# A change to a kernel

A Trainium2 kernel in Tile. Each change is traced through the code before it is run; then its result is given, and at the end why.

## The inputs

From the reference program:

~~~python
D_MODEL = 1024
BATCH = 1
SEQ = 256
DEPTH = 1
CHUNK = 64
D_MIX = 2 * D_MODEL
SSD_WIDTH = D_MIX // 2
SSD_HEAD_DIM = 64
SSD_HEADS = SSD_WIDTH // SSD_HEAD_DIM
SSD_GROUPS = 2
SSD_HPG = SSD_HEADS // SSD_GROUPS
SSD_STATE = 128
SSD_CONV = 4
SSD_CONV_CH = SSD_WIDTH + 2 * SSD_GROUPS * SSD_STATE
SC_WIDTH = D_MIX - SSD_WIDTH
SC_GROUP_DIM = 64
SC_GROUPS = SC_WIDTH // SC_GROUP_DIM
SC_CONV = 3
IN_COLS = SSD_WIDTH + SSD_CONV_CH + SSD_HEADS + 3 * SC_WIDTH
N_EXPERT_GROUPS = 4
EXPERTS_PER_GROUP = 8
N_EXPERTS = N_EXPERT_GROUPS * EXPERTS_PER_GROUP
TOP_K_IN_GROUP = 2
D_FF_EXPERT = D_MODEL // 2
EXPERT_BLOCK = 128
EPS = 1e-6
D_MIX_2 = D_MODEL
D_LRU = D_MIX_2 // 2
LRU_BLOCKS = 8
LRU_BLOCK = D_LRU // LRU_BLOCKS
CONV_WIDTH = 4
LRU_C = 8.0
GLA_HEADS = 4
GLA_DV = (D_MIX_2 - D_LRU) // GLA_HEADS
GLA_DK = GLA_DV // 2
GLA_K = GLA_HEADS * GLA_DK
GLA_V = GLA_HEADS * GLA_DV
GATE_RANK = 16
GATE_TAU = 16.0
D_FF = ((8 * D_MODEL // 3 + 255) // 256) * 256
def setup_inputs(seed=0):
    out = dict(first_inputs(seed))
    for name, value in second_inputs(seed + 1).items():
        if name != "x":
            out[name + "_2"] = value
    return out
def setup_inputs(seed=0):
    import zlib
    import numpy as np
    out = dict(_drawn_inputs(seed))
    spreads = {}
    factors = {'norm1_2': 2.931,
     'lru_ba_2': 42.729,
     'lru_bi_2': 33.63,
     'gla_b_alpha_2': 8.0,
     'gla_norm_2': 6.733,
     'norm2_2': 4.272,
     'final_norm_2': 7.755,
     'conv_b_2': 4.27}
    for name, (base, spread) in spreads.items():
        noise = np.random.default_rng([zlib.crc32(name.encode()), seed]).standard_normal(out[name].shape)
        drawn = base * np.exp(spread * noise) if base else spread * noise
        out[name] = __import__('jax').numpy.asarray(drawn.astype(out[name].dtype))
    for name, factor in factors.items():
        out[name] = (out[name] * factor).astype(out[name].dtype)
    return out
~~~

## The kernel

This version passes the check below. Parts that the changes do not touch are left out, as marked.

~~~python
from collections import deque
from contextlib import ExitStack
import concourse.bass as bass
import concourse.tile as tile
from concourse import mybir
from concourse._compat import with_exitstack
F32 = mybir.dt.float32
F32R = mybir.dt.float32r
I32 = mybir.dt.int32
BF16 = mybir.dt.bfloat16
AF = mybir.ActivationFunctionType
ALU = mybir.AluOpType
AX = mybir.AxisListType
PSUM = bass.MemoryType.PSUM
D = 1024
T = 256
NE = 32
CAP = 32
EPS = 1e-6
# ... lines 20 to 35 left out
def kernel_body(ctx: ExitStack, tc: tile.TileContext, *aps, dbg=None, stage=9):
    nc = tc.nc
    A = dict(zip(_INS, aps))
    out = aps[len(_INS)]
    V, S, P, G = nc.vector, nc.scalar, nc.tensor, nc.gpsimd
# ... lines 41 to 43 left out
    const = ctx.enter_context(tc.tile_pool(name="const", bufs=1, reuse_waits="tile"))
    ring = ctx.enter_context(tc.tile_pool(name="ring", bufs=RING))
    split = ctx.enter_context(tc.tile_pool(name="split", bufs=1, reuse_waits="tile"))
    big = ctx.enter_context(tc.tile_pool(name="big", bufs=1, reuse_waits="tile"))
    ctx.enter_context(tc.manual_schedule())
    small = ctx.enter_context(tc.tile_pool(name="small", bufs=2))
    pa = ctx.enter_context(ExitStack())
    work = pa.enter_context(tc.tile_pool(name="pa", bufs=1, reuse_waits="tile"))
    x_in = A["x"].rearrange("o (a p) d -> p (o a) d", p=128)
    h = big.tile([128, 2, D], F32, name="h")
# ... lines 54 to 56 left out
    G.iota(iot, pattern=[[1, 128]], base=0, channel_multiplier=-1)
    ident = const.tile([128, 128], F32, name="ident")
    V.tensor_scalar(ident, iot, 0.0, None, op0=ALU.is_equal)
    identb = const.tile([128, 128], BF16, name="identb")
    V.tensor_scalar(identb, iot, 0.0, None, op0=ALU.is_equal)
    after = const.tile([128, 128], BF16, name="after")
    V.tensor_scalar(after, iot, 0.0, -1.0e30, op0=ALU.is_lt, op1=ALU.mult)
    strict = const.tile([128, 128], F32, name="strict")
    V.tensor_scalar(strict, iot, 0.0, None, op0=ALU.is_gt)
# ... lines 66 to 68 left out
    def gain_rows(nm, eng=None):
        t = big.tile([128, D], F32, name="gain", tag="gain", bufs=2)
        ap = A[nm]
        (eng or nc.sync).dma_start(t, bass.AP(tensor=ap.tensor, offset=ap.offset, ap=[[0, 128], [1, D]]))
# ... lines 73 to 90 left out
    c_gn = r2.add(vec("gla_norm_2"), 1)
# ... lines 92 to 97 left out
    def more_raw(pool, n):
        raws.update(i=0, pool=pool, n=n)
# ... lines 100 to 103 left out
            return ring.tile(shape, F32, name="raw", tag="raw")
# ... lines 105 to 111 left out
    def raw_rows(ap, k0, n=4):
        t = raw_tile([128, 4, D])
# ... lines 114 to 133 left out
    G.iota(wfirst, pattern=[[-1, NE]], base=NE, channel_multiplier=0, allow_small_or_imprecise_dtypes=True)
    slots = const.tile([128, 128], F32, name="slots")
    G.iota(slots, pattern=[[1, 128]], base=-FAR, channel_multiplier=0, allow_small_or_imprecise_dtypes=True)
    fold = const.tile([64, 32], F32, name="fold")
    cols1 = const.tile([128, 128], F32, name="cols1")
    cols2 = const.tile([128, 128], F32, name="cols2")
# ... lines 140 to 153 left out
    def rsqrt_of(v, y, tmp, steps=3):
        V.tensor_scalar(tmp.bitcast(I32), v.bitcast(I32), 1, None, op0=ALU.logical_shift_right)
        V.tensor_scalar(y.bitcast(I32), tmp.bitcast(I32), -1.0, MAGIC, op0=ALU.mult, op1=ALU.add)
        for _ in range(steps):
            V.scalar_tensor_tensor(tmp, y, -0.5, y, op0=ALU.mult, op1=ALU.mult)
            V.tensor_tensor(tmp, tmp, v, op=ALU.mult)
            V.scalar_tensor_tensor(y, tmp, 1.5, y, op0=ALU.add, op1=ALU.mult)
    def token_rstd(src, scratch):
# ... lines 162 to 166 left out
        V.tensor_scalar(v, ss, 1.0 / D, EPS, op0=ALU.mult, op1=ALU.add)
        y = small.tile([128, 2], F32, name="y")
        tmp = small.tile([128, 2], F32, name="tmp")
        rsqrt_of(v, y, tmp)
# ... lines 171 to 177 left out
        V.tensor_scalar(t.bitcast(I32), v.bitcast(I32), 1, None, op0=ALU.logical_shift_right)
# ... lines 179 to 185 left out
    def to_channels(src, tiles, hi, lo):
        for a, n, _ in HALF:
# ... lines 188 to 192 left out
            S.activation(hi[:, ks, ts], pt, AF.Copy)
            V.tensor_tensor(lo[:, ks, ts], pt, hi[:, ks, ts].bitcast(F32), op=ALU.subtract)
# ... lines 195 to 197 left out
    def across_mm(dg, dst, p):
        P.matmul(p, ones, dg.rearrange("p a b -> p (a b)"), start=True, stop=True)
        S.activation(dst, p, AF.Copy)
    lo_on = [V]
    def hilo(src, shape, bufs=4):
        hi = split.tile([128, 1024], F32R, name="hi", tag="hi", bufs=bufs)
        lo = split.tile([128, 1024], F32R, name="lo", tag="lo", bufs=bufs)
        n = shape[0] * shape[1]
        hv = hi[:, :n].rearrange("p (a b) -> p a b", a=shape[0])
        lv = lo[:, :n].rearrange("p (a b) -> p a b", a=shape[0])
        S.activation(hv, src, AF.Copy)
        lo_on[0].tensor_tensor(lv, src, hv.bitcast(F32), op=ALU.subtract)
# ... lines 210 to 216 left out
    def at(i, f, *args):
        due.setdefault(i, []).append((f, args))
    def later(n, f, *args):
        at(cur[0] + n, f, *args)
    pre = {}
    def at_pre(i, f, *args):
        pre.setdefault(i, []).append((f, args))
    def later_pre(n, f, *args):
        at_pre(cur[0] + n, f, *args)
    def run_units(units, ahead=2, ready=(), pool=lambda i: False):
        n = len(units)
        ready = list(ready)
        while len(ready) < min(ahead, n):
            ready.append(units[len(ready)][0]())
        prev = None
        for i in range(n):
            cur[0] = i
            lo_on[0] = G if pool(i + ahead) else V
            if len(ready) <= i + ahead < n:
                ready.append(units[i + ahead][0]())
            for f, args in pre.pop(i, []):
                f(*args)
            res = units[i][1](ready[i])
            ready[i] = None
            if prev:
                prev()
            for f, args in due.pop(i, []):
                f(*args)
            prev = (lambda f=units[i][2], r=res: f(r)) if units[i][2] else None
        lo_on[0] = V
        cur[0] = n
        if prev:
            prev()
        while due or pre:
            cur[0] = min([*due, *pre])
            for f, args in pre.pop(cur[0], []) + due.pop(cur[0], []):
                f(*args)
# ... lines 254 to 258 left out
        S.activation(u, u, AF.Exp, scale=-1.0)
        for f in log1p_steps(u, dst):
            f()
    def conv_taps(dst, o, w, n):
        S.activation(dst, o, AF.Copy, scale=w(n - 1))
# ... lines 264 to 266 left out
    wg, wu, wd = A["w_gate"][0], A["w_up"][0], A["w_down"][0]
    EW = {}
    eloads = deque((e, m) for e in range(NE) for m in "gud")
    def load_expert():
        if eloads:
            e, m = eloads.popleft()
            if m == "d":
                EW[e, m] = raw_rows(wd[e], 0)
            else:
                t = raw_tile([128, 8, 512])
                nc.sync.dma_start(t, (wg if m == "g" else wu)[e].rearrange("(k p) c -> p k c", p=128))
                EW[e, m] = t
            if not eloads:
                more_raw(None, 0)
        elif skip:
            skip.pop()
        else:
            load_next2()
# ... lines 285 to 291 stand in the diff
            loads2.append((("fo", c // 2), 0))
    loads2.append((("fo", 5), 0))
    def load_next2():
        if loads2:
            nm, c0 = loads2.popleft()
            if nm[0] == "wo":
                R2[nm] = raw_rows(wo2, 4 * nm[1])
            elif nm[0] == "fo":
                R2[nm] = raw_rows(wfo, 4 * nm[1], min(4, NF - 4 * nm[1]))
            elif nm[0] == "fi":
                t = R2[nm] = raw_tile([128, 8, 2, 256])
                for i in range(2):
                    c0 = i * 128 * NF + nm[1] * 256
                    nc.sync.dma_start(t[:, :, i, :], wfi[:, c0:c0 + 256].rearrange("(k p) c -> p k c", p=128))
            else:
                R2[nm] = raw_cols("w_in_2", c0)
    def piece_split(e, j):
        return hilo(EW[e, "g" if j < 4 else "u"][:, 2 * (j % 4):2 * (j % 4) + 2, :], (2, 512))
    wo = A["w_out"][0]
# ... lines 311 to 317 left out
    pend = deque([("bc", 2048), ("xs0", 1024), ("xs1", 1536),
                  ("c0", 3600), ("v0", 4624), ("b0", 2576), ("c1", 4112), ("v1", 5136), ("b1", 3088),
                  ("z0", 0), ("z1", 512), (2, None), (3, None), (0, None), (1, None)])
    def load_next():
        if pend:
            nm, c0 = pend.popleft()
            R[nm] = raw_cols("w_in", c0, 4 if nm == "bc" else 1) if c0 is not None else raw_rows(wo, 4 * nm)
# ... lines 325 to 328 left out
    with ExitStack() as pp:
        psp = pp.enter_context(tc.tile_pool(name="psA0", bufs=1, space=PSUM, reuse_waits="tile"))
        xn = work.tile([128, 2, D], F32, name="xn", tag="xdt")
        norm_rows(xn, h, gmix)
        to_channels([xn[:, a, :] for a in range(2)], lambda a, n: psp.tile([128, 4, 128], F32, name="tp", tag="tp", bufs=4), hnh, hnl)
    ps = psum_a.enter_context(tc.tile_pool(name="psA", bufs=1, space=PSUM, reuse_waits="tile"))
    sums = ps.tile([64, T], F32, name="sums")
    def col_unit(src, c0, after, m=128):
        def sp():
            return hilo(src()[:, :, c0:c0 + m], (8, m))
        def mm(w):
            o = ps.tile([128, T], F32, name="mm", tag="mm", bufs=3)
            for k in range(8):
                mm3(o[:m], w[0][:, k, :], w[1][:, k, :], hnh[:, k, :], hnl[:, k, :], k == 0, k == 7)
            return o
        return sp, mm, after
# ... lines 345 to 355 left out
    def turned(dst_shape, rows):
        n = rows.shape[0]
        pt = ps.tile(dst_shape, F32, name="tp", tag="tp")
# ... lines 359 to 361 left out
    def turned_back(tok, n):
        pt = ps.tile([16, T], F32, name="tp", tag="tp")
# ... lines 364 to 368 left out
    def dt_a():
        S.activation(nega, alog, AF.Exp)
        V.tensor_copy(ts32[0], turned([128, 2, 16], dtx))
        later(1, dt_b)
    def dt_b():
        softplus_parts(ts32[0], ts32[1], ts32[2])
        later(1, dt_c)
    def dt_c():
# ... lines 377 to 379 left out
        later(1, dt_d)
    def dt_d():
# ... lines 382 to 385 left out
        later(1, dt_e)
    def dt_e():
        S.activation(ach[0:16, :], ac, AF.Copy)
        V.tensor_tensor(ach[32:48, :], ac, ach[0:16, :].bitcast(F32), op=ALU.subtract)
# ... lines 390 to 393 left out
    def turn_rows(rows, cols, r0, n):
        tr = ps.tile([128, 128], F32, name="tp", tag="tp")
        P.transpose(tr[:, :n], rows[r0:r0 + n, :], ident[r0:r0 + n, r0:r0 + n])
        V.tensor_copy(cols[:, r0:r0 + n], tr[:, :n])
    def after_xbc(dst, t):
        def f(o):
            acc = work.tile([128, T], F32, name="cacc", bufs=2)
            conv_taps(acc, o, lambda j: cols1[:, c_cw + 12 * j + t:c_cw + 12 * j + t + 1], 4)
            later(1, lambda: S.activation(dst, acc, AF.Silu, bias=cols1[:, c_cb + t:c_cb + t + 1]))
            if t == 11 or t in (3, 7):
                load_next()
        return f
    cb = work.tile([128, 2, 384], F32, name="cb")
    def do_cb(g):
        p = ps.tile([128, 384], F32, name="tp", tag="tp")
        P.matmul(p[:, 0:256], bc[:, g, 0:128], bc[:, 2 + g, :], start=True, stop=True)
        P.matmul(p[:, 256:384], bc[:, g, 128:256], bc[:, 2 + g, 128:256], start=True, stop=True)
        S.activation(cb[:, g, :], p, AF.Copy)
    xdt = {}
    def do_xdt(j):
        if j == 0:
            xdt["t"] = work.tile([128, 2, D], F32, name="xdt", tag="xdt")
        p = ps.tile([128, 2, 128], F32, name="tp", tag="tp")
# ... lines 417 to 423 left out
    def do_decay(j):
        e = work.tile([128, 2, 384], F32, name="ed", bufs=3)
        for i in range(2):
            hd = 2 * j + i
            p = ps.tile([128, 384], F32, name="acb", tag="acb", bufs=2)
            sl = sel[:, hd:hd + 1].to_broadcast([64, 128])
# ... lines 430 to 433 left out
            for b, r in enumerate((2, 4, 3)):
                s = slice(b * 128, (b + 1) * 128)
                S.activation(e[:, i, s], p[:, s], AF.Exp, bias=tmaj[:, r, hd:hd + 1])
# ... lines 437 to 447 left out
    def do_ysq(j):
# ... lines 449 to 455 left out
        later(1, sm)
    def after_z(j):
        def f(o):
            z = work.tile([128, T], F32, name="cacc", bufs=2)
            S.activation(z, o, AF.Silu)
            V.tensor_tensor(xs[:, j, :], xs[:, j, :], z, op=ALU.mult)
            later(1, do_ysq, j)
            if j % 4 == 3:
                load_next()
        return f
    sst = {}
    def rows_rstd(src, n, c, key):
        v = work.tile([16, T], F32, name="rr" + key)
        sst[key] = v
        S.activation(v[:n], src, AF.Copy, scale=1.0 / c)
        def mid():
            V.tensor_scalar(ts32[0][:, :, :n], turned([128, 2, 16], v[:n])[:, :, :n], EPS, None, op0=ALU.add)
            rsqrt_of(ts32[0][:, :, :n], ts32[1][:, :, :n], ts32[2][:, :, :n])
        def end():
            S.activation(v[:n], turned_back(ts32[1], n)[:n], AF.Copy)
        later(1, mid)
        later(2, end)
    def do_ssd_scale(g):
        p = ps.tile([128, T], F32, name="tp", tag="tp")
# ... lines 480 to 483 left out
    def make_selb():
        sst["selb"] = selb = work.tile([16, D], F32, name="selb", tag="bc")
        G.tensor_copy(selb.rearrange("p (h c) -> p h c", h=16),
# ... lines 487 to 496 left out
    def after_c(j):
        def f(o):
            if j % 4 == 0:
                scc["t"] = work.tile([128, 4, T], F32, name="scc", tag="scc")
            S.activation(scc["t"][:, j % 4, :], o, AF.Copy)
            if j % 4 == 3:
                load_next()
        return f
    def after_v(j):
        def f(o):
            u = scc["t"][:, j % 4, :]
            V.tensor_tensor(u, u, o, op=ALU.mult)
            later(1, conv_taps, sc[:, j, :], u,
                  lambda i: cols1[:, c_scw + 8 * i + j:c_scw + 8 * i + j + 1], 3)
            if j % 4 == 3:
                load_next()
        return f
    def after_b(j):
        def f(o):
            V.tensor_tensor(sc[:, j, :], sc[:, j, :], o, op=ALU.mult)
            later(1, do_scsq, j)
            if j % 4 == 3:
                load_next()
        return f
    def do_scsq(j):
# ... lines 522 to 527 left out
        later(1, sm)
# ... lines 529 to 531 left out
    units = [col_unit(src("bc"), t * 128, after_xbc(bc[:, t, :], 8 + t)) for t in range(4)]
    units.append(col_unit(lambda: wdt, 0, after_dt, m=16))
    units += [col_unit(src(f"xs{t // 4}"), (t % 4) * 128, after_xbc(xs[:, t, :], t)) for t in range(8)]
# ... lines 535 to 561 left out
    def split_rows(m, g):
        if g == 0:
            yhi[m] = work.tile([128, 8, T], F32R, name="yhi", tag=("hnh", "xdt")[m])
            if m == 0:
                lo = work.tile([128, 8, T], F32R, name="ylo", tag="hnl")
# ... lines 567 to 573 left out
    def row_unit(k, i):
        def sp():
            return hilo(R[k // 4][:, k % 4:k % 4 + 1, :], (1, D))
        def mm(w):
# ... lines 578 to 618 left out
        G.tensor_tensor(gains[2], gains[2], gains[1], op=ALU.mult)
# ... lines 620 to 627 left out
    mx = mx_stack.enter_context(tc.tile_pool(name="mx", bufs=1, reuse_waits="tile"))
# ... lines 629 to 636 left out
    L = ps.tile([128, 2, 36], F32, name="L", tag="acb", bufs=2)
# ... lines 638 to 643 left out
            pt = ps.tile([128, 4, 128], F32, name="tp", tag=("mm", "tp", "mm", "yp")[2 * a + n], bufs=(3, 1, 3, 1)[2 * a + n])
# ... lines 645 to 694 left out
    og, o1, o2 = t1(4, "og"), t1(NE, "o1"), t1(NE, "o2")
    el, At = t1(NE, "el"), t1(NE, "At")
    gl = L[:, :, 0:4]
# ... lines 698 to 731 left out
        V.tensor_scalar(g1, d, 1.0, None, op0=ALU.add)
        V.tensor_tensor(g1, g1, gw, op=ALU.mult)
        V.reciprocal(g1, g1)
        V.tensor_tensor(g2, g1, d, op=ALU.mult)
# ... lines 736 to 740 left out
    with ExitStack() as pp:
# ... lines 742 to 767 left out
        V.tensor_tensor(ex, gl, bcl(mg, 4), op=ALU.subtract)
        V.tensor_tensor(d, m2, m1, op=ALU.subtract)
        HS = {}
        def gather(g, hf):
# ... lines 772 to 785 left out
            S.activation(xv[:, :, :, 0:32], src, AF.Copy)
            V.tensor_tensor(xv[:, :, :, 32:64], src, xv[:, :, :, 0:32].bitcast(F32), op=ALU.subtract)
        P1, PY = {}, {}
        def piece(e, j):
            x0 = 64 * (e % 4)
            def mm(w):
# ... lines 792 to 800 left out
            return (lambda: piece_split(e, j)), mm, None
        def evac(e, i):
            t = mx.tile([64, 512], F32, name=f"p1s{i}")
            S.activation(t, P1[e, i], AF.Copy)
            P1[e, i] = t
        def turn(e):
# ... lines 807 to 811 left out
            sg = mx.tile([128, 4, 32], F32, name="sg", bufs=1)
            S.activation(sg, p[:, :, 0:32], AF.Silu)
            HS[e] = mx.tile([128, 4, 32], F32, name="hs", bufs=1)
            V.tensor_tensor(HS[e], sg, p[:, :, 32:64], op=ALU.mult)
# ... lines 816 to 825 left out
        def y_out(g):
            yh = split.tile([128, D], F32R, name="hi", tag="hi", bufs=4)
            yl = split.tile([128, D], F32R, name="lo", tag="lo", bufs=4)
            gs = CT[g][1]
            for n in range(2):
                ns = slice(n * 512, (n + 1) * 512)
                S.activation(yh[:, ns], PY[g][n], AF.Copy, scale=gs)
                V.scalar_tensor_tensor(yl[:, ns], PY[g][n], gs, yh[:, ns].bitcast(F32), op0=ALU.mult, op1=ALU.subtract)
            ysb[g] = yh, yl
        def combine(g, a, after=None):
# ... lines 836 to 843 left out
        def overflow():
            mr_stack.close()
            over = nc.values_load(cmax[0:1, 0:1], min_val=0, max_val=T)
            with tc.If(over > CAP), ExitStack() as ov:
                op_ = ov.enter_context(tc.tile_pool(name="ov", bufs=1))
                ow = ov.enter_context(tc.tile_pool(name="ow", bufs=2))
                def block(e, base):
# ... lines 851 to 870 left out
                    for nm, w in (("og", wg), ("ou", wu)):
# ... lines 872 to 880 left out
                    sg = op_.tile([128, 512], F32, name="osg")
                    S.activation(sg, pgu[0], AF.Silu)
                    V.tensor_tensor(sg, sg, pgu[1], op=ALU.mult)
                    p = ps.tile([128, 4, 128], F32, name="gp", tag="gp")
                    for f in range(4):
                        P.transpose(p[:, f, :], sg[:, f * 128:(f + 1) * 128], ident)
                    ht = op_.tile([128, 4, 128], F32, name="oht")
                    V.tensor_copy(ht, p)
                    y = op_.tile([128, D], F32, name="oy")
# ... lines 890 to 914 left out
        X2, early2 = {}, []
        def pools2():
            hn = ctx.enter_context(tc.tile_pool(name="hn", bufs=1, side="right", reuse_waits="tile"))
            X2["pool"] = ExitStack()
            xc = X2["pool"].enter_context(tc.tile_pool(name="xc", bufs=1, side="right", reuse_waits="tile"))
            X2["hi"], X2["lo"] = [hn.tile([128, 8, T], F32R, name=f"hn{i}") for i in "hl"]
            X2["g"], X2["x"] = [xc.tile([128, 2, D], F32, name=n) for n in ("g2", "xn2")]
            X2["sh"], X2["sg"] = [small.tile([128, 2, 2], F32, name=f"s{i}") for i in "hg"]
        def start2(a, n, ns):
            (V if a else G).tensor_tensor(X2["x"][:, a, ns], h[:, a, ns], gains[2][:, ns], op=ALU.mult)
            if not a:
                S.activation(X2["g"][:, a, ns], h[:, a, ns], AF.Square, accum_out=X2["sh"][:, a, n:n + 1])
        def split2(n):
            for _ in range(n):
                early2.append(hilo(*([(wz2, (8, 16))] + [(R2["kq"][:, :, 256 + j * 128:384 + j * 128], (8, 128))
                                                         for j in range(2)])[len(early2)]))
# ... lines 931 to 933 left out
        ps = pp.enter_context(tc.tile_pool(name="psE", bufs=1, space=PSUM, reuse_waits="tile"))
# ... lines 935 to 944 left out
        for e in range(NE):
            b = 8 * (e + 1)
            at(b - 4, evac, e, 0)
            at(b, evac, e, 1)
# ... lines 949 to 960 left out
        run_units([piece(e, j) for e in range(NE) for j in range(8)], ready=early)
        split2(1)
        to_channels([X2["x"][:, a, :] for a in range(2)], lambda a, n: ps.tile([128, 4, 128], F32, name="tp", tag=("p1", "p1", "p2", "gp")[2 * a + n],
                                                  bufs=(2, 2, 1, 1)[2 * a + n]), X2["hi"], X2["lo"])
        g2 = X2["g"]
        for a, n, ns in HALF:
            if a:
                S.activation(g2[:, a, ns], h[:, a, ns], AF.Square, accum_out=X2["sh"][:, a, n:n + 1])
        for a, n, ns in HALF:
            G.tensor_tensor(g2[:, a, ns], h[:, a, ns], gains[1][:, ns], op=ALU.mult)
            S.activation(X2["x"][:, a, ns], g2[:, a, ns], AF.Square, accum_out=X2["sg"][:, a, n:n + 1])
# ... lines 972 to 974 left out
    if stage == 2:
        X2["pool"].close()
        return
    with ExitStack() as pc:
        hnh, hnl = X2["hi"], X2["lo"]
        gains += [gain_rows("norm2_2", nc.gpsimd), gain_rows("final_norm_2", nc.gpsimd)]
        mix = ExitStack()
        mw = mix.enter_context(tc.tile_pool(name="mw", bufs=1, reuse_waits="tile"))
        rsb = mw.tile([128, T], F32, name="rsb")
        v1, v2, y1, y2, t2 = [small.tile([128, 2], F32, name=f"w{i}") for i in range(5)]
        dg = mw.tile([128, 2, 128], F32, name="dg", tag="sq2", bufs=2)
        def scales2():
            V.tensor_tensor(v1, X2["sh"][:, :, 0], X2["sh"][:, :, 1], op=ALU.add)
            V.tensor_tensor(v2, X2["sg"][:, :, 0], X2["sg"][:, :, 1], op=ALU.add)
            V.tensor_scalar(v1, v1, 1.0 / D, EPS, op0=ALU.mult, op1=ALU.add)
            V.tensor_scalar(t2, v1, EPS, None, op0=ALU.mult)
            V.scalar_tensor_tensor(v2, v2, 1.0 / D, t2, op0=ALU.mult, op1=ALU.add)
            rstd_chain(v2, y2, t2)
            across(y2, dg)
        def rows2_():
            rstd_chain(v1, y1, t2)
            for a in range(2):
                V.tensor_scalar(h[:, a, :], X2["g"][:, a, :], y1[:, a:a + 1], None, op0=ALU.mult)
            dump("x2", h)
        psm = ExitStack()
        ps = psm.enter_context(tc.tile_pool(name="psC", bufs=1, space=PSUM, reuse_waits="tile"))
        def buf(name, tag=None, dt=F32):
            return mw.tile([128, 4, T], dt, name=name, tag=tag or name)
        wab = [mw.tile([128, 4, 128], F32, name=f"wab{i}", tag=f"wab{i}") for i in range(2)]
        for t, src_ in zip(wab, (wa2, wi2)):
            G.memset(t, 0.0)
            for s in range(2):
                r = slice(s * 64, (s + 1) * 64)
                G.tensor_copy(t[r, :, r], src_[r])
        diag = mw.tile([128, 128], F32, name="diag")
        G.memset(diag, 0.0)
        for s in range(2):
            G.memset(diag[s * 64:(s + 1) * 64, s * 64:(s + 1) * 64], 1.0)
        cmask = mw.tile([128, T], F32, name="cmask")
        G.memset(cmask, 1.0)
        G.memset(cmask.rearrange("p (c t) -> p c t", c=4)[:, :, 0:1], 0.0)
        xf, rg, ix = [buf(n) for n in ("xf", "rg", "ix")]
        al = s2 = gl = vt = None
        def more_bufs():
            nonlocal al, s2, gl, vt
            X2["pool"].close()
            mw2 = mix.enter_context(tc.tile_pool(name="mw2", bufs=1, side="right", reuse_waits="tile"))
            al, s2, gl, vt = [mw2.tile([128, 4, T], F32, name=n, tag=n) for n in ("al", "s2", "gl", "vt")]
            vt = vt.rearrange("p (a c) t -> p a (c t)", a=2)
            X2["mw2"] = mw2
        def after_lx(t):
            def f(o):
                def w(j):
                    return cols2[:, c_cw2 + 4 * j + t:c_cw2 + 4 * j + t + 1]
                a = xf[:, t, :]
                x = rg[:, t, :]
                V.tensor_tensor(x, o, rsb, op=ALU.mult)
                def first():
                    S.activation(a, x, AF.Identity, scale=w(3), bias=cols2[:, c_cb2 + t:c_cb2 + t + 1])
                def rest():
                    for j in (2, 1, 0):
                        s = 3 - j
# ... lines 1037 to 1051 stand in the diff
            G.tensor_tensor(ix[:, t, :], ix[:, t, :], xf[:, t, :], op=ALU.mult)
        def lru_exp():
# ... lines 1054 to 1064 stand in the diff
        act = {}
# ... lines 1066 to 1080 stand in the diff
        eb = mw.tile([128, 2, 4], F32, name="eb")
        c4 = "p j (c t) -> p j c t"
# ... lines 1083 to 1103 stand in the diff
                V.tensor_tensor_scan(zu[:, j, :], cmask, zb[:, j, :], 0.0, op0=ALU.mult, op1=ALU.add)
            bv = zu.rearrange(c4, c=4)
            be = bv[:, :, :, 63:64]
            V.tensor_tensor(za.rearrange(c4, c=4), be.to_broadcast([128, 2, 4, 64]), bv, op=ALU.subtract)
            later(1, lambda: [S.activation(za, za, AF.Exp, scale=1.0 / 16),
                              S.activation(eb.unsqueeze(3), be, AF.Exp, scale=1.0 / 16)])
            later(2, kq_decay)
        def kq_decay():
            V.tensor_tensor(kd, kd, za, op=ALU.mult)
            V.tensor_tensor(qd.rearrange(c4, c=4), qs.rearrange(c4, c=4),
                            eb.unsqueeze(3).to_broadcast([128, 2, 4, 64]), op=ALU.mult)
        def after_k(j):
            return lambda o: V.tensor_tensor(kd[:, j, :], o, rsb, op=ALU.mult)
        def after_q(j):
            def f(o):
                V.scalar_tensor_tensor(qs[:, j, :], o, 0.125, rsb, op0=ALU.mult, op1=ALU.mult)
                if j == 1:
                    load_next2()
            return f
        def k_turn():
            p = ps.tile([128, 2, 256], F32, name="tp", tag="tp")
            for a in range(2):
# ... lines 1126 to 1132 stand in the diff
            def mm(w):
                if i == 0:
                    Z["v"] = [ps.tile([128, 512], F32, name="op", tag="op", bufs=2) for _ in range(2)]
                for a in range(2):
                    ts = slice(a * 128, (a + 1) * 128)
                    for kk in range(2):
                        k = 2 * i + kk
                        P.matmul(Z["v"][a], hnh[:, k, ts], w[0][:, kk, :], start=(k == 0), stop=False)
                        P.matmul(Z["v"][a], hnh[:, k, ts], w[1][:, kk, :], start=False, stop=False)
                        P.matmul(Z["v"][a], hnl[:, k, ts], w[0][:, kk, :], start=False, stop=(k == 7))
            def af(_):
                for a in range(2):
                    S.activation(vt[:, a, :], Z["v"][a], AF.Copy, scale=y2[:, a:a + 1])
                load_next2()
# ... lines 1147 to 1155 stand in the diff
                         vt[r, c // 2, hd * 128:(hd + 1) * 128], start=True, stop=True)
            def fin():
                if c == 0:
                    V.tensor_copy(st[1], p)
                else:
# ... lines 1161 to 1167 stand in the diff
            for s in range(2):
                p = ps.tile([128, 2, 128], F32, name="sc", tag=("tq", "ss")[s])
# ... lines 1170 to 1186 stand in the diff
            r = slice((hd % 2) * 64, (hd % 2) * 64 + 64)
            j = hd // 2
            p = ps.tile([128, T], F32, name="op", tag="op", bufs=2)
            for a in range(2):
                P.matmul(p[:, a * 128:(a + 1) * 128], vt[:, a, hd * 128:(hd + 1) * 128], sT[a][:, hd, :],
                         start=(a == 0), stop=False)
            for c in range(1, 4):
                P.matmul(p[:, c * 64:(c + 1) * 64], st[c][r, j, :], qd[r, j, c * 64:(c + 1) * 64],
                         start=False, stop=(c == 3))
            sq = mw.tile([128, T], F32, name="sq2", bufs=2)
            def evac():
                S.activation(sq, p, AF.Square)
                V.tensor_scalar(Z["og"][:, hd, :], p, cols2[:, c_gn:c_gn + 1], None, op0=ALU.mult)
            def sums_():
# ... lines 1201 to 1208 stand in the diff
            S.activation(Z["nv"], Z["ss"], AF.Copy, scale=1.0 / 128)
        def gla_norm1():
# ... lines 1211 to 1234 stand in the diff
            if k == 0:
                for i, (a, n, _) in enumerate(HALF):
                    po[a, n] = ps.tile([128, 512], F32, name="po", tag=tags[i], bufs=3 if tags[i] == "mm" else 2)
            for a in range(2):
                ts = slice(a * 128, (a + 1) * 128)
                for n in range(2):
                    ns = slice(n * 512, (n + 1) * 512)
# ... lines 1242 to 1251 stand in the diff
        def src2(nm):
            return lambda: R2[nm]
# ... lines 1254 to 1284 stand in the diff
        at(4, more_bufs)
# ... lines 1286 to 1293 stand in the diff
        to_channels(x3, lambda a, n: ps.tile([128, 4, 128], F32, name="tp", tag=("tp", "tq", "ss", "mm")[2 * a + n],
                                             bufs=(1, 1, 1, 3)[2 * a + n]), hnh, hnl)
        psm.close()
        mix.close()
        dump("x3", h)
        late = pc.enter_context(tc.tile_pool(name="late", bufs=1, reuse_waits="tile"))
        xn = late.tile([128, 2, D], F32, name="xn3")
        rsb = late.tile([128, T], F32, name="rsb3")
        dg = late.tile([128, 2, 128], F32, name="dg3")
        junk = late.tile([128, 512], F32, name="junk")
        def squares():
            for a, n, ns in HALF:
                S.activation(junk, h[:, a, ns], AF.Square, accum_out=X2["sh"][:, a, n:n + 1])
        def mean_rstd():
            V.tensor_tensor(v1, X2["sh"][:, :, 0], X2["sh"][:, :, 1], op=ALU.add)
            V.tensor_scalar(v1, v1, 1.0 / D, EPS, op0=ALU.mult, op1=ALU.add)
            rstd_chain(v1, y1, t2)
        squares()
        with ExitStack() as pp:
            ps = pp.enter_context(tc.tile_pool(name="psF", bufs=1, space=PSUM, reuse_waits="tile"))
            sgf, actf = {}, {}
            def gate_unit(f):
                def after(o):
                    t = sgf[f] = late.tile([128, T], F32, name="sgf", bufs=3)
                    V.tensor_tensor(t, o, rsb, op=ALU.mult)
                    def silu():
                        S.activation(t, t, AF.Silu)
                        G.tensor_tensor(t, t, rsb, op=ALU.mult)
                    later(1, silu)
                return col_unit(lambda: R2["fi", f // 2][:, :, 0, :], (f % 2) * 128,
                                after if f else lambda o: later(1, after, o))
            def up_unit(f):
                def after(o):
                    later(1, gated, o)
                    if f % 2 == 1:
                        load_next2()
                def gated(o):
                    t = sgf.pop(f)
                    V.tensor_tensor(t, t, o, op=ALU.mult)
                    later(1, act_split, f, t)
                return col_unit(lambda: R2["fi", f // 2][:, :, 1, :], (f % 2) * 128,
                                after if f else lambda o: later(1, after, o))
            def act_split(f, t):
                hi = late.tile([128, T], F32R, name="ah", bufs=5)
                lo = late.tile([128, T], F32R, name="al", bufs=5)
                S.activation(hi, t, AF.Copy)
                V.tensor_tensor(lo, t, hi.bitcast(F32), op=ALU.subtract)
                actf[f] = hi, lo
            def out_unit(f):
                def mm(w):
                    rows_mm(f, NF, *actf.pop(f), w, ("po", "po", "pp", "pp"))
                    if f % 4 == 3:
                        load_next2()
                return (lambda: hilo(R2["fo", f // 4][:, f % 4:f % 4 + 1, :], (1, D))), mm, None
            units = []
            for f in range(NF):
                units += [gate_unit(f), up_unit(f)]
                if f >= 3:
                    units.append(out_unit(f - 3))
            units += [out_unit(NF - 3), out_unit(NF - 2), out_unit(NF - 1)]
            at(0, lambda: [mean_rstd(), across(y1, dg)])
            at_pre(2, lambda: across_mm(dg, rsb, ps.tile([128, T], F32, name="rsp", tag="rsp")))
            run_units(units, ready=early3)
            for a, n, ns in HALF:
                V.tensor_tensor(h[:, a, ns], h[:, a, ns], po[a, n], op=ALU.add)
                G.tensor_tensor(xn[:, a, ns], h[:, a, ns], gains[4][:, ns], op=ALU.mult)
# ... lines 1360 to 1362 left out
        for a, n, ns in HALF:
            if n == 0:
                S.activation(xn[:, a, ns], xn[:, a, ns], AF.Copy, scale=y1[:, a:a + 1])
# ... lines 1366 to 1374 left out
def kernel(**inputs):
# ... lines 1376 to 1382 left out
    for name in _INS:
        a = _np.ascontiguousarray(inputs[name])
        arrays[f"in_{name}_dram"] = a
        args.append(nc.dram_tensor(f"in_{name}_dram", a.shape, _mybir.dt.from_np(a.dtype), kind="ExternalInput").ap())
    for i, (shape, dtype) in enumerate(_OUTS):
        dt = _mybir.dt.from_np(_np.dtype(dtype))
        args.append(nc.dram_tensor(f"out_{i}_dram", shape, dt, kind="ExternalOutput").ap())
# ... lines 1390 to 1393 left out
~~~

## The check

Each version is built for the chip and then run in the instruction-level simulator with its race detector on. The run must end, and the outputs must be finite and agree with the reference within bounds. A version can fail by a data race, a semaphore race, a deadlock, NaN or inf, wrong values, a read of memory that it has not written, or a refusal by the build. The simulator fills memory that was never written with NaN and refuses most reads of bytes that still belong to an earlier tile. Tile gives a tile its slot at its first write; tiles of one tag take their slots in the order in which the code first writes them, while other ready work may be reordered; a deadlock over slots is found when the kernel is built.

## Change 1, to the kernel above

~~~diff
--- before.py
+++ after.py
@@ -285,7 +285,7 @@
     wo2, wfi, wfo = A["w_out_2"][0], A["w_ffn_in_2"][0], A["w_ffn_out_2"][0]
     skip = [0, 0]
     R2 = {}
-    loads2 = deque([("kq", 1024), ("lx", 0), ("v", 1536), ("lg", 512), ("g", 2048), (("wo", 0), 0), (("wo", 1), 0)])
+    loads2 = deque([("kq", 1024), ("v", 1536), ("lx", 0), ("g", 2048), ("lg", 512), (("wo", 1), 0), (("wo", 0), 0)])
     for c in range(11):
         loads2.append((("fi", c), 0))
         if c % 2 == 1:
@@ -1037,15 +1037,15 @@
                         V.scalar_tensor_tensor(a[:, s:], x[:, :T - s], w(j), a[:, s:], op0=ALU.mult, op1=ALU.add)
                 later(1, first)
                 later(1, rest)
-                later(2, gate_mm, t)
+                later_pre(3, gate_mm, t)
                 if t == 3:
                     load_next2()
             return f
         def gate_mm(t):
-            p = ps.tile([128, 2, T], F32, name="tp", tag=("tp", "tq")[t % 2])
+            p = ps.tile([128, 2, T], F32, name="tp", tag="tq")
             for i in range(2):
                 P.matmul(p[:, i, :], wab[i][:, t, :], xf[:, t, :], start=True, stop=True)
-            later(1, gate_act, t, p)
+            later(0, gate_act, t, p)
         def gate_act(t, p):
             for i, (dst, c) in enumerate(((rg, c_ba), (ix, c_bi))):
                 S.activation(dst[:, t, :], p[:, i, :], AF.Sigmoid, bias=cols2[:, c + t:c + t + 1])
@@ -1054,11 +1054,11 @@
             for t in range(4):
                 S.activation(al[:, t, :], rg[:, t, :], AF.Exp, scale=sp8[:, 4 + t:5 + t])
                 S.activation(rg[:, t, :], rg[:, t, :], AF.Tanh, scale=sp8[:, t:t + 1])
-        def lru_sqrt():
-            V.tensor_tensor(s2, al, al, op=ALU.mult)
+            G.tensor_tensor(s2, al, al, op=ALU.mult)
+        def lru_q():
             V.scalar_tensor_tensor(s2, s2, 1.0, rg, op0=ALU.add, op1=ALU.mult)
+        def lru_u():
             S.activation(s2, s2, AF.Sqrt)
-        def lru_u():
             G.tensor_tensor(s2, s2, ix, op=ALU.mult)
         def lru_scan(t):
             V.tensor_tensor_scan(rg[:, t, :], al[:, t, :], s2[:, t, :], 0.0, op0=ALU.mult, op1=ALU.add)
@@ -1066,15 +1066,17 @@
         def after_lg(t):
             def f(o):
                 V.tensor_tensor(gl[:, t, :], o, rsb, op=ALU.mult)
-                later(1, lambda: S.activation(gl[:, t, :], gl[:, t, :], AF.Gelu_apprx_tanh))
                 if t == 3:
                     load_next2()
             return f
+        def lru_gelu():
+            S.activation(gl, gl, AF.Gelu_apprx_tanh)
         def lru_out(t):
             if t == 0:
                 act["lh"], act["ll"] = [X2["mw2"].tile([128, 4, T], F32R, name="l" + n, tag=n) for n in ("al", "s2")]
             V.tensor_tensor(gl[:, t, :], gl[:, t, :], rg[:, t, :], op=ALU.mult)
             S.activation(act["lh"][:, t, :], gl[:, t, :], AF.Copy)
+        def lru_lo(t):
             V.tensor_tensor(act["ll"][:, t, :], gl[:, t, :], act["lh"][:, t, :].bitcast(F32), op=ALU.subtract)
         zs = mw.tile([16, T], F32, name="zs", tag="zs")
         zb, zu, za, kd, qs, qd = [mw.tile([128, 2, T], F32, name=n, tag=n) for n in ("zb", "zu", "za", "kd", "qs", "qd")]
@@ -1083,21 +1085,21 @@
         Z = {}
         def after_z(o):
             later(1, lambda: V.tensor_tensor(zs, o[:16], rsb[:16], op=ALU.mult))
-            later(2, zf)
+            later_pre(2, zf)
         def zf():
             Z["p"] = p = ps.tile([128, 2, T], F32, name="tp", tag="tp")
             for j in range(2):
                 P.matmul(p[:, j, :], wal[:, j * 128:(j + 1) * 128], zs, start=True, stop=True)
-            later(1, zexp)
+            later(0, zexp)
         def zexp():
             for j in range(2):
                 V.tensor_scalar(zb[:, j, :], Z["p"][:, j, :], cols2[:, c_gb + j:c_gb + j + 1], None, op0=ALU.add)
             S.activation(zu, zb, AF.Abs)
             S.activation(zu, zu, AF.Exp, scale=-1.0)
             poly = log1p_steps(zu, za)
-            for i in range(3):
-                later(1 + i, lambda fs=poly[4 * i:4 * i + 4]: [f() for f in fs])
-            later(4, la)
+            for i, (b, e) in enumerate(((0, 3), (3, 6), (6, 8), (8, 10))):
+                later(1 + i, lambda fs=poly[b:e]: [f() for f in fs])
+            later(5, la)
         def la():
             V.scalar_tensor_tensor(zb, zb, 0.0, za, op0=ALU.min, op1=ALU.subtract)
             for j in range(2):
@@ -1126,7 +1128,7 @@
                 for j in range(2):
                     P.transpose(p[:, a, j * 128:(j + 1) * 128], kd[:, j, a * 128:(a + 1) * 128], ident)
             Z["kdt"] = mw.tile([128, 2, T], F32, name="kdt", tag="zb")
-            later(1, V.tensor_copy, Z["kdt"], p)
+            later(0, V.tensor_copy, Z["kdt"], p)
         def v_unit(i):
             def sp():
                 return hilo(R2["v"][:, 2 * i:2 * i + 2, :], (2, 512))
@@ -1147,9 +1149,9 @@
             return sp, mm, af if i == 3 else None
         st = [None] + [mw.tile([128, 2, 128], F32, name=f"st{c}") for c in range(1, 4)]
         sT = {}
-        def update(c, tag):
+        def update(c):
             r = slice((c % 2) * 64, (c % 2) * 64 + 64)
-            p = ps.tile([128, 2, 128], F32, name="tp", tag=tag)
+            p = ps.tile([128, 2, 128], F32, name="tp", tag="tp")
             for hd in range(4):
                 o0 = (hd % 2) * 64
                 P.matmul(p[o0:o0 + 64, hd // 2, :], Z["kdt"][r, c // 2, hd * 64:(hd + 1) * 64],
@@ -1161,7 +1163,7 @@
                     for j in range(2):
                         V.scalar_tensor_tensor(st[c + 1][:, j, :], st[c][:, j, :], eb[:, j, c:c + 1], p[:, j, :],
                                                op0=ALU.mult, op1=ALU.add)
-            later(1, fin)
+            later(0, fin)
         def scores(a):
             sT[a] = mw.tile([128, 4, 128], F32, name="sT", tag=f"wab{a}")
             ts = slice(a * 128, (a + 1) * 128)
@@ -1170,17 +1172,23 @@
                 r = slice(s * 64, s * 64 + 64)
                 for j in range(2):
                     P.matmul(p[:, j, :], kd[r, j, ts], qs[r, j, ts], start=True, stop=True)
-                later(1, lambda p=p, s=s: V.tensor_tensor(sT[a][:, s::2, :], p,
+                later(0, lambda p=p, s=s: V.tensor_tensor(sT[a][:, s::2, :], p,
                                                           diag[:, None, :].to_broadcast([128, 2, 128]), op=ALU.mult))
         def after_g(hd):
             def f(o):
-                if hd == 0:
-                    Z["sg"] = buf("sg", "ix")
-                V.tensor_tensor(Z["sg"][:, hd, :], o, rsb, op=ALU.mult)
-                later(1, lambda: S.activation(Z["sg"][:, hd, :], Z["sg"][:, hd, :], AF.Silu))
+                if hd % 2 == 0:
+                    Z["sg", hd // 2] = mw.tile([128, 2, T], F32, name="sg", tag=("zu", "za")[hd // 2])
+                V.tensor_tensor(Z["sg", hd // 2][:, hd % 2, :], o, rsb, op=ALU.mult)
                 if hd == 3:
                     load_next2()
             return f
+        def g_silu():
+            for i in range(2):
+                S.activation(Z["sg", i], Z["sg", i], AF.Silu)
+        def og_gate():
+            for i in range(2):
+                o = Z["og"][:, 2 * i:2 * i + 2, :]
+                G.tensor_tensor(o, o, Z["sg", i], op=ALU.mult)
         def attend(hd):
             if hd == 0:
                 Z["og"] = buf("og", "xf")
@@ -1201,8 +1209,8 @@
                 if hd == 0:
                     Z["ss"] = ps.tile([4, T], F32, name="ss", tag="ss")
                 P.matmul(Z["ss"], col4[:, 3 - hd:7 - hd], sq, start=(hd == 0), stop=(hd == 3))
-            later(1, evac)
-            later(2, sums_)
+            later(0, evac)
+            later_pre(1, sums_)
         n3 = [mw.tile([128, 2, 4], F32, name=f"n{i}") for i in range(3)]
         def gla_norm0():
             Z["nv"] = mw.tile([4, T], F32, name="nv", tag="zs")
@@ -1211,24 +1219,28 @@
             p = ps.tile([128, 2, 4], F32, name="tp", tag="tp")
             for b in range(2):
                 P.transpose(p[:, b, :], Z["nv"][:, b * 128:(b + 1) * 128], ident[:4, :4])
-            V.tensor_scalar(n3[0], p, EPS, None, op0=ALU.add)
-            rsqrt_of(*n3)
+            def fin():
+                V.tensor_scalar(n3[0], p, EPS, None, op0=ALU.add)
+                rsqrt_of(*n3)
+            later(0, fin)
         def gla_norm2():
             p = ps.tile([4, T], F32, name="tp", tag="tp")
             for b in range(2):
                 P.transpose(p[:, b * 128:(b + 1) * 128], n3[1][:, b, :], ident)
-            S.activation(Z["nv"], p, AF.Copy)
+            later(0, lambda: S.activation(Z["nv"], p, AF.Copy))
         def gla_scale(i):
-            p = ps.tile([128, 2, T], F32, name="bn", tag=("tp", "tq")[i])
+            Z["bn", i] = p = ps.tile([128, 2, T], F32, name="bn", tag=("tp", "tq")[i])
             for n in range(2):
                 hd = 2 * i + n
                 P.matmul(p[:, n, :], ident[:4, hd:hd + 1].to_broadcast([4, 128]), Z["nv"], start=True, stop=True)
+        def gla_split(i):
             o = Z["og"][:, 2 * i:2 * i + 2, :]
-            V.tensor_tensor(o, o, p, op=ALU.mult)
-        def gla_split():
-            act["gh"], act["gl"] = buf("gh", "rg", F32R), buf("gl_", "ix", F32R)
-            S.activation(act["gh"], Z["og"], AF.Copy)
-            V.tensor_tensor(act["gl"], Z["og"], act["gh"].bitcast(F32), op=ALU.subtract)
+            V.tensor_tensor(o, o, Z["bn", i], op=ALU.mult)
+            hi = mw.tile([128, 2, T], F32R, name="gh", tag=("wab0", "wab1")[i])
+            lo = mw.tile([128, 2, T], F32R, name="gl_", tag=("kd", "qs")[i])
+            S.activation(hi, o, AF.Copy)
+            V.tensor_tensor(lo, o, hi.bitcast(F32), op=ALU.subtract)
+            act[i] = hi, lo
         po = {}
         def rows_mm(k, n_k, a_hi, a_lo, w, tags=None):
             wh, wl = w
@@ -1242,10 +1254,14 @@
                     P.matmul(po[a, n], a_hi[:, ts], wh[:, 0, ns], start=(k == 0), stop=False)
                     P.matmul(po[a, n], a_hi[:, ts], wl[:, 0, ns], start=False, stop=False)
                     P.matmul(po[a, n], a_lo[:, ts], wh[:, 0, ns], start=False, stop=(k == n_k - 1))
-        def row_unit2(k):
+        def row_unit2(i):
+            k = (i + 4) % 8
             def mm(w):
-                hi, lo = (act["lh"], act["ll"]) if k < 4 else (act["gh"], act["gl"])
-                rows_mm(k, 8, hi[:, k % 4, :], lo[:, k % 4, :], w, ("op", "op", "mm", "mm"))
+                if k < 4:
+                    hi, lo = [act[n][:, k, :] for n in ("lh", "ll")]
+                else:
+                    hi, lo = [t[:, k % 2, :] for t in act[k // 2 - 2]]
+                rows_mm(i, 8, hi, lo, w, ("op", "op", "mm", "mm"))
                 if k % 4 == 3:
                     load_next2()
             return (lambda: hilo(R2["wo", k // 4][:, k % 4:k % 4 + 1, :], (1, D))), mm, None
@@ -1254,31 +1270,34 @@
         units = [col_unit(lambda: wz2, 0, after_z, m=16)]
         units += [col_unit(src2("kq"), 256 + j * 128, after_k(j)) for j in range(2)]
         units += [col_unit(src2("kq"), j * 128, after_q(j)) for j in range(2)]
+        units += [v_unit(i) for i in range(4)]
         units += [col_unit(src2("lx"), t * 128, after_lx(t)) for t in range(4)]
-        units += [v_unit(i) for i in range(4)]
+        units += [col_unit(src2("g"), t * 128, after_g(t)) for t in range(4)]
         units += [col_unit(src2("lg"), t * 128, after_lg(t)) for t in range(4)]
-        units += [col_unit(src2("g"), t * 128, after_g(t)) for t in range(4)]
-        units += [row_unit2(k) for k in range(8)]
-        at(11, k_turn)
-        at(13, lru_exp)
-        at(12, scores, 0)
-        at(14, lru_sqrt)
-        at(13, scores, 1)
-        at(15, lru_u)
-        at(14, update, 0, "tp")
-        at(14, update, 1, "tq")
-        at(15, update, 2, "tp")
+        units += [row_unit2(i) for i in range(8)]
+        at_pre(11, k_turn)
+        at_pre(11, scores, 0)
+        at_pre(12, scores, 1)
+        for c in range(3):
+            at_pre(12 + c, update, c)
+        for hd in range(4):
+            at_pre(15 + hd // 2, attend, hd)
+        at(17, gla_norm0)
+        at_pre(18, gla_norm1)
+        at_pre(19, gla_norm2)
+        at(18, g_silu)
+        at(19, og_gate)
+        for i in range(2):
+            at_pre(20, gla_scale, i)
+            at(20, gla_split, i)
+        at(17, lru_exp)
+        at(18, lru_q)
+        at(19, lru_u)
         for t in range(4):
-            at(16 + t // 2, lru_scan, t)
-            at(18 + t, lru_out, t)
-            at(17 + t // 2, attend, t)
-        at(23, lambda: G.tensor_tensor(Z["og"], Z["og"], Z["sg"], op=ALU.mult))
-        at(21, gla_norm0)
-        at(22, gla_norm1)
-        at(23, gla_norm2)
-        at(24, gla_scale, 0)
-        at(24, gla_scale, 1)
-        at(24, gla_split)
+            at(20 + t // 2, lru_scan, t)
+            at(23, lru_out, t)
+            at(24, lru_lo, t)
+        at(22, lru_gelu)
         at(0, scales2)
         at_pre(2, lambda: across_mm(dg, rsb, ps.tile([128, T], F32, name="rsp", tag="tq")))
         at(3, rows2_)
@@ -1286,8 +1305,8 @@
         early3 = []
         for j in range(2):
             at(len(units) - 2 + j, lambda j=j: early3.append(hilo(R2["fi", 0][:, :, j, 0:128], (8, 128))))
-        run_units(units, ready=early2, pool=lambda i: i in (6, 8, 10, 12))
-        x3 = [X2["mw2"].tile([128, D], F32, name="x3", tag=n) for n in ("al", "s2")]
+        run_units(units, ready=early2, pool=lambda i: i in (6, 8, 10, 12, 14, 16))
+        x3 = [X2["mw2"].tile([128, D], F32, name="x3", tag=n) for n in ("gl", "vt")]
         for a, n, ns in HALF:
             V.tensor_tensor(h[:, a, ns], h[:, a, ns], po[a, n], op=ALU.add)
             (V if a else G).tensor_tensor(x3[a][:, ns], h[:, a, ns], gains[3][:, ns], op=ALU.mult)
~~~

### Trace

1. Diff hunks in order.
- `loads2`: the order of the weight loads becomes kq, v, lx, g, lg, wo1, wo0.
- `after_lx`/`gate_mm`: moved to `later_pre(3, ...)`, PSUM tag "tq" only, `gate_act` by `later(0)`.
- `lru_exp`, `lru_q`, `lru_u`: s2 products are regrouped, the square on GpSimd.
- `after_lg`/`lru_gelu`, `lru_out`/`lru_lo`: one Gelu over gl; the lo half is split off.
- `after_z`, `zf`, `zexp`: pre slots, poly slices (0,3),(3,6),(6,8),(8,10), `la` at +5.
- `k_turn`, `update`, `scores`: copies by `later(0)`; `update` uses only "tp". `sT` keeps tag `wab{a}`.
- `after_g`, `g_silu`, `og_gate`: sg moves to tags zu and za.
- `attend`: evac by `later(0)`, `sums_` by `later_pre(1)`. og keeps tag "xf".
- `gla_norm1`, `gla_norm2`, `gla_scale`, `gla_split`: gh on wab0/wab1, gl_ on kd/qs.
- `row_unit2`: k = (i+4) % 8.
- units and the `at`/`at_pre` table: new order and indices.
- tail: pool indices; x3 takes tags gl and vt.

2. Unit positions. z is 0, k is 1–2, q is 3–4, v is 5–8, lx is 9–12, g is 13–16, lg is 17–20, rows are 21–28. In `run_units`, trip i runs the pre list, then the matmuls of unit i, then the after of unit i-1, then due list i. So the after of unit u runs with `cur[0]` equal to u+1.

3. Does `later(0, ...)` get lost? `due.pop(i, [])` removes the list before its members run, so a `later(0)` from a due function would fall to the final drain. The callers here are `gate_mm`, `zf`, `k_turn`, `update`, `scores`, `attend`, `gla_norm1` and `gla_norm2`, each called from a pre list. Pre lists run before due is popped, so all land in the same trip.

4. Loads. Unit 5 is split at trip 3 and reads `R2["v"]`; v is second in the queue after kq, lx third. The loader calls follow q1, v3, lx3, g3, lg3 and the rows. What was preloaded before this phase is partly left out. For the rows, i=0 gives k=4, reading `R2["wo", 1]`, which is now ahead of wo0 in the queue. i=3 gives k=7 and i=7 gives k=3, both with `k % 4 == 3`, so two loads are issued as before.

5. The z chain. The after of z runs at trip 1, zs is written at due 2, `zf` runs at pre 3, `zexp` at due 3. The poly parts run at 4, 5, 6, 7, `la` at 8, the exps at 9, `kq_decay` at 10. The former slices covered up to 12 entries, the new ones 10. The body of `log1p_steps` is left out, so whether it holds ten steps cannot be settled here. At pre 11 `k_turn` and `scores` find kd and qs decayed or written: kd at 2–3 and 10, qs at 4–5.

6. The lx chain. The after of lx t runs at trip 10+t, `first` and `rest` write `xf[:, t]` at due 11+t, and `later_pre(3, gate_mm, t)` puts the gate matmuls at pre 13+t. t=0 is pre 13, t=1 is 14, t=3 is 16. Each reads `wab[i][:, t, :]` and `xf[:, t, :]`: `P.matmul(p[:, i, :], wab[i][:, t, :], xf[:, t, :], ...)`. `gate_act` follows at due 13 to 16, and its tail reads xf in `G.tensor_tensor(ix[:, t, :], ix[:, t, :], xf[:, t, :], ...)`.

7. Who shares the slots of wab? `wab` tiles have tags wab0 and wab1 in `mw`, bufs=1. `scores(a)` makes `sT[a] = mw.tile([128, 4, 128], F32, name="sT", tag=f"wab{a}")`. `at_pre(11, scores, 0)` leads to the first write of `sT[0]` at due 11, and `at_pre(12, scores, 1)` to that of `sT[1]` at due 12. Are the readers of wab done by then? Before the change lx sat at 5–8, `gate_mm` at 8–11, and `scores` at 12 and 13, so they were. Now `gate_mm` runs at 13, 14, 15 and 16, all after both writes in program order.

8. Does this resolve by waiting? The slot of wab0 is free only once all accesses of `wab[0]` have run, the last being `gate_mm(3)` at pre 16. The sT write is a VectorE op in the due 11 list. `gate_mm(3)` needs `xf[:, 3]`, whose `V.scalar_tensor_tensor` taps come at due 14, behind the sT write on VectorE under `manual_schedule()`. Under `manual_schedule()` VectorE keeps the written order, so the taps cannot overtake. So sT waits for `gate_mm(3)`, that waits for the taps, and those wait for sT: a cycle.

9. A second path closes the same cycle through TensorE. `at_pre(15 + hd // 2, attend, hd)` puts `attend(0)` and `attend(1)` at pre 15, reading `sT[a][:, hd, :]`. They precede `gate_mm(3)` at pre 16 on TensorE, while sT cannot exist until `gate_mm(3)` is done.

10. og on xf. `attend(0)` makes `Z["og"] = buf("og", "xf")` and evac writes it at due 15. xf is still read by `gate_mm(3)` at pre 16 and by the GpSimd product of `gate_act(3)` at due 16. That is another wait on a later reader: `gate_mm(3)` writes a "tq" tile, and `sums_` in pre 16 needs sq, which evac also writes.

11. Other reuses, briefly. sg on zu and za is first written at trip 14, after their last use at due 10: clean. kdt on zb at due 11 follows the scan of `la` at 8. gh on wab0 at due 20 follows the last `attend` at pre 16. act lh and ll on al and s2 at due 23 follow the scans at 20 and 21. x3 on gl and vt follows `lru_lo` at 24.

12. Weighing. The wab/sT cycle holds on every schedule that keeps the written order, and og/xf repeats the pattern. Stale data would need the slot to be handed over while its old tile still has readers; since a slot is released only after all of them, the forecast is that the build reports a deadlock over slots, before any value or race can be examined.

Verdict before the run: it deadlocks (chance of passing: 3 in 100).

### Result

The version deadlocked.

~~~text
DeadlockException: Deadlock detected!
Tile sT_6898 (needed by I-6936, InstTensorTensor from kernel.py::1175) is waiting for a slot of tag 'wab0' of pool 'mw' (bufs=1); all of that tag's slots are held by wab0_6510.
Tile sc_6943 (needed by I-6944, InstMatmult from kernel.py::1174) is waiting for a slot of tag 'tq' of pool 'psC' (bufs=1); all of that tag's slots are held by sc_6899.
Tile raw_7230 (needed by I-7231, InstDMACopy from kernel.py::305) is waiting for a slot of tag 'raw' (without tag= or offset=, a tile's tag is its name) of pool 'ring' (bufs=5); all of that tag's slots are held by raw_6385, raw_6418, raw_6760, raw_6852, raw_7025.
If the tiles on a line above must be live at the same time, raise bufs= for their tag or give some of them another tag.
  line 1409, in kernel: with _tile.TileContext(nc) as tc:
~~~

## Trying a fix

Step 7 found it, and step 10 its twin on `xf`: `sT_6898`, first written by I-6936 (line 1175), waits for `wab0_6510`. `sc_6899` keeps `tq` until I-6936 reads it, so `sc_6943` waits; `raw_7230` stalls behind. Both reuses need buffers whose readers have finished.

~~~diff
--- before.py
+++ after.py
@@ -1166,5 +1166,5 @@
             later(0, fin)
         def scores(a):
-            sT[a] = mw.tile([128, 4, 128], F32, name="sT", tag=f"wab{a}")
+            sT[a] = mw.tile([128, 4, 128], F32, name="sT", tag=("zu", "za")[a])
             ts = slice(a * 128, (a + 1) * 128)
             for s in range(2):
@@ -1178,5 +1178,5 @@
             def f(o):
                 if hd % 2 == 0:
-                    Z["sg", hd // 2] = mw.tile([128, 2, T], F32, name="sg", tag=("zu", "za")[hd // 2])
+                    Z["sg", hd // 2] = mw.tile([128, 2, T], F32, name="sg", tag=("kd", "qs")[hd // 2])
                 V.tensor_tensor(Z["sg", hd // 2][:, hd % 2, :], o, rsb, op=ALU.mult)
                 if hd == 3:
@@ -1188,9 +1188,7 @@
         def og_gate():
             for i in range(2):
-                o = Z["og"][:, 2 * i:2 * i + 2, :]
+                o = Z["og", i]
                 G.tensor_tensor(o, o, Z["sg", i], op=ALU.mult)
         def attend(hd):
-            if hd == 0:
-                Z["og"] = buf("og", "xf")
             r = slice((hd % 2) * 64, (hd % 2) * 64 + 64)
             j = hd // 2
@@ -1205,5 +1203,7 @@
             def evac():
                 S.activation(sq, p, AF.Square)
-                V.tensor_scalar(Z["og"][:, hd, :], p, cols2[:, c_gn:c_gn + 1], None, op0=ALU.mult)
+                if hd % 2 == 0:
+                    Z["og", hd // 2] = mw.tile([128, 2, T], F32, name="og", tag=("zb", "qd")[hd // 2])
+                V.tensor_scalar(Z["og", hd // 2][:, hd % 2, :], p, cols2[:, c_gn:c_gn + 1], None, op0=ALU.mult)
             def sums_():
                 if hd == 0:
@@ -1235,5 +1235,5 @@
                 P.matmul(p[:, n, :], ident[:4, hd:hd + 1].to_broadcast([4, 128]), Z["nv"], start=True, stop=True)
         def gla_split(i):
-            o = Z["og"][:, 2 * i:2 * i + 2, :]
+            o = Z["og", i]
             V.tensor_tensor(o, o, Z["bn", i], op=ALU.mult)
             hi = mw.tile([128, 2, T], F32R, name="gh", tag=("wab0", "wab1")[i])
~~~

`zu` and `za` are idle after trip 10 and take `sT` at 11 and 12. `kd` and `qs` are idle after pre 12 and take `sg` from 14 to 19, before `gl_` at 20. `zb` is idle after pre 14 and `qd` after pre 16, just before each half of `og`. Every moved tile is 2 KiB per partition, so space does not grow. The left-out `log1p_steps` and a hidden second fault remain as risks, but the printed order has no cycle. Chance of passing: 85 in 100.

The patched version passed the check.

The run confirms that the patched version builds and passes the check; it was not run on a chip. The patch cures the fault for the check and adds no order the code needs to avoid: every operation keeps its trip, and only the `sg` tags of the change are moved. The `og` edits were not tested apart from those to `sT`, so the twin on `xf` is not proven by a run. No further place shows in the printed lines.

## Why change 1 failed

The message shows the first half of the rule: a slot passes on only after the old tile's last access. The second half, that each engine keeps the written order under `tc.manual_schedule()`, is inferred: the matmul I-6944 is stuck, and `gate_mm`, written behind it, never frees `wab0`. Under `tc.manual_schedule()` a tile may therefore take a tag with bufs=1 only where no access of the old tile is written, on its engine, behind something that waits for the new one.

Before the change lx was units 5 to 8, so `gate_mm` had ended at trip 11, ahead of `scores` at 12 and 13. `attend` started at 17, long after the last read of xf.

On a chip. The build stops while the instructions are being ordered, so no program exists and nothing reaches a chip.

The trace in hindsight. Steps 7 and 8 decided it. The trace missed the nearest link, the "tq" tile that stops TensorE at pre 12; its own paths through the VectorE taps and `attend` also close the cycle on the printed order. Step 10 found the og/xf conflict but gave a reason that closes nothing: "`sums_` in pre 16 needs sq". `sums_` is appended after `gate_mm(3)`, and sq is written before the og write. The blocker is `attend(2)`, first in pre 16, needing an "op" slot (bufs=2) held for the evacs (not run alone). Step 11 puts both lh and ll at due 23, but ll is first written by `lru_lo` at due 24; this changes nothing in its finding. Step 5 left open whether the new slices cover `log1p_steps`; the patched version keeps them and its values passed the check.

To carry over. When units are reordered or a step is moved, compare, for every tag that more tiles use than it has slots, the new tile's first write with the last access of the tile whose slot it takes. If that access is now written later, look for the engine queue or PSUM slot that closes the cycle.
